# A change to a kernel

A Trainium2 kernel in raw Bass. Each change is traced through the code before it is run; then its result is given, and at the end why.

## The inputs

From the reference program:

~~~python
D_MODEL = 1024
BATCH = 1
SEQ = 512
DEPTH = 2
DEC_BATCH = 8
DEC_SEQ = 8
PAST_LEN = 256
PAGE_SIZE = 128
EPS = 1e-6
DN_HEADS = 4
DN_HEAD_DIM = 128
DN_WIDTH = DN_HEADS * DN_HEAD_DIM
CONV_WIDTH = 4
DN_CHUNK = 64
SWA_GROUPS = ((128, 1), (512, 4), (2048, 16))
N_SWA_GROUPS = len(SWA_GROUPS)
SWA_HEADS = 4
SWA_HEAD_DIM = 64
SWA_WIDTH = N_SWA_GROUPS * SWA_HEADS * SWA_HEAD_DIM
SWA_OUT = SWA_HEADS * SWA_HEAD_DIM
SWA_BLOCK = 128
ROPE_THETA = 10000.0
POOL_WINDOWS = (2, 4, 8, 16)
N_POOL_GROUPS = len(POOL_WINDOWS)
POOL_GROUP = 384
POOL_WIDTH = N_POOL_GROUPS * POOL_GROUP
POOL_BUF = max(POOL_WINDOWS) - 1
N_BRANCH = 3
IN_SIZES = (3 * DN_WIDTH, DN_WIDTH, DN_HEADS, DN_HEADS, 3 * SWA_WIDTH, POOL_WIDTH, N_BRANCH * D_MODEL)
IN_COLS = sum(IN_SIZES)
PEER_KEYS = 128
PEER_EXPERTS = PEER_KEYS * PEER_KEYS
PEER_HEADS = 8
PEER_TOPK = 16
PEER_DKEY = 256
PEER_BLOCK = 128
kernel_name = "hybrid_deltanet_dilated_pool_peer_step"
~~~

The reference program's inputs, by name, type and shape:

~~~text
x_prompt: float32 [1, 512, 1024]
x_sample: float32 [8, 8, 1024]
state_delta: float32 [2, 8, 4, 128, 128]
state_conv: float32 [2, 8, 3, 1536]
cache_win0: float32 [2, 8, 128, 2, 4, 64]
cache_win1: float32 [2, 8, 256, 2, 4, 64]
cache_win2: float32 [2, 8, 256, 2, 4, 64]
state_pool: float32 [2, 8, 15, 1536]
norm_mix: float32 [2, 1024]
w_in: float32 [2, 1024, 8968]
conv_w: float32 [2, 4, 1536]
a_log: float32 [2, 4]
dt_bias: float32 [2, 4]
dn_norm: float32 [2, 128]
w_pool: float32 [2, 4, 384, 384]
pool_scale: float32 [2, 1536]
w_branch: float32 [2, 2304, 1024]
w_out: float32 [2, 1024, 1024]
norm_ffn: float32 [2, 1024]
peer_query: float32 [2, 1024, 2048]
peer_subkeys: float32 [2, 2, 128, 128]
peer_up: float32 [2, 16384, 1024]
peer_down: float32 [2, 16384, 1024]
norm_final: float32 [1024]
~~~

## The kernel

This version passes the check below. Parts that the changes do not touch are left out, as marked.

~~~python
import itertools
import math
import numpy as np
from contextlib import ExitStack
import concourse.bass as bass
from concourse import mybir
F32 = mybir.dt.float32
U32 = mybir.dt.uint32
ALU = mybir.AluOpType
ACT = mybir.ActivationFunctionType
AX = mybir.AxisListType
D = 1024
DEPTH = 2
SEQ, NB, NT = 512, 8, 8
# ... lines 15 to 20 left out
SLOTS, SD = 4, 64
# ... lines 22 to 30 left out
KEYS, PH, TOPK = 128, 8, 16
EXPERTS = KEYS * KEYS
NQ = PH * 2
P = 128
TILES = 5
KT = D // P
NS = NB * NT
TOK = SEQ + NS
# ... lines 39 to 45 left out
def cols(n):
    return slice(n * P, n * P + ROWS[n])
# ... lines 48 to 103 left out
        self.loaded = make("loaded")
# ... lines 105 to 115 left out
        self.pe_c = make("pe_c")
        self.pe_d = make("pe_d")
        self.pe_e = make("pe_e")
        self.act_a = make("act_a")
        self.act_b = make("act_b")
        self.act_c = make("act_c")
        self.act_d = make("act_d")
        self.act_e = make("act_e")
# ... lines 124 to 135 left out
        self.normed = make("normed")
        self.turned = make("turned")
# ... lines 138 to 155 left out
        self.out_sum = experts("out_sum")
        self.x_added = experts("x_added")
        self.hT_a = experts("hT_a")
        self.hT_b = experts("hT_b")
        self.scored0 = experts("scored0")
# ... lines 161 to 179 left out
        self.pool_stored = keep("pool_stored")
# ... lines 181 to 190 left out
AT_MIX, AT_LATE, AT_WORK = 0, 8192, 16384
# ... lines 192 to 217 left out
def ident(g, rows=P):
    return table(g, "ident", rows)[:, 0:rows]
# ... lines 220 to 224 left out
    g.turn = 1 - g.turn
    g.s = g.sets[g.turn]
def clear_other_set(pool, g):
    for first, last in g.runs[1 - g.turn]:
        pool.sem_clear(range(first, last + 1))
def clear_single(pool, runs):
    for first, last in runs:
# ... lines 232 to 303 left out
        last = nc.tensor.matmul(part_b(g, u), weights(k), rhs(k)[:, HALF:TOK], start=k == 0, stop=k == nk - 1)
# ... lines 305 to 313 left out
def load_slabs(sp, g, ring, sources, ahead=0):
# ... lines 315 to 331 left out
def delta_stage(nc, g, t, o, l, slab):
# ... lines 333 to 338 left out
    ring = inner("ring", [P, 2, 4096])
# ... lines 340 to 506 left out
def delta_chunks(nc, g, t, o, l, zT, cc, vecs, ab, heads, gb, sb, slab):
# ... lines 508 to 513 left out
    qT = lambda n, h: cc[:, h, cols(n)]
# ... lines 515 to 530 left out
    turn = lambda unit: units.index(unit) % 2 if units.index(unit) >= wide else 0
# ... lines 532 to 540 left out
    with nc.Block() as block:
        @block.tensor
        def _(pe):
# ... lines 544 to 607 left out
            for k, step in enumerate(steps):
# ... lines 609 to 612 left out
                if k == TILES + 1:
                    pe.wait_ge(s.banks_read, TILES)
                    pe.wait_ge(s.act_c, TILES)
# ... lines 616 to 624 left out
        def _(act):
# ... lines 626 to 631 left out
            for u in range(BY_DVE, 2 * TILES):
                act.wait_ge(s.pe_e, u + 1)
                nc.scalar.copy(rows_from(u), g.ps[0:ROWS[u // 2], u % 2, :]).then_inc(s.act_e, 1)
            for k, step in enumerate(steps):
                if k < TILES:
# ... lines 637 to 642 left out
                    nc.scalar.activation(egr[:, (n % 2) * 512:(n % 2) * 512 + H * r].rearrange("p (h c) -> p h c", h=H),
                                         bank(2, P, r), ACT.Exp).then_inc(s.act_c, 1)
                for n, j in step:
                    if j:
# ... lines 647 to 649 left out
                        nc.scalar.copy(heads_of(mid, n), bank(mid_bank((n, j)), ROWS[n], ROWS[n])).then_inc(s.act_a, 1)
        @block.vector
        def _(dve):
# ... lines 653 to 659 left out
            for u in range(BY_DVE):
                dve.wait_ge(s.pe_e, u + 1)
# ... lines 662 to 677 left out
            def products(n):
                r = ROWS[n]
                dve.wait_ge(s.act_d, 2 * n + 2)
                dve.wait_ge(s.pe_d, n + 1)
# ... lines 682 to 685 left out
                dve.wait_ge(s.act_c, n + 1)
# ... lines 687 to 693 left out
                nc.vector.tensor_tensor(cc[:, 0:H, cols(n)], cc[:, 0:H, cols(n)], e, ALU.mult).then_inc(s.dve_c, 1)
# ... lines 695 to 763 left out
    with nc.Block() as block:
        @block.sync
        def _(sp):
            for h in range(H):
                sp.dma_start(st[:, h], layer(t["state_delta"], l)[:, h].rearrange("b d e -> d b e")).then_inc(s.loaded, 16)
# ... lines 769 to 775 left out
        def _(pe):
            def carried(n):
                pe.wait_ge(s.dve_b, n)
                pe.wait_ge(s.act_a, n + 1)
# ... lines 780 to 787 left out
            def states(n):
# ... lines 789 to 794 left out
                last.then_inc(s.pe_c, 1)
            def outputs(n):
                if n == 1:
                    pe.wait_ge(s.act_a, 4)
                if n >= 2:
                    pe.wait_ge(s.normed, n - 1)
# ... lines 801 to 805 left out
                last.then_inc(s.pe_d, 1)
            def turns(n):
                pe.wait_ge(s.normed, n + 1)
                if n:
                    pe.wait_ge(s.out_done, n)
                else:
                    pe.wait_ge(s.act_a, 5)
                for h in range(H):
                    last = nc.tensor.transpose(g.ps[:, 0, h * P:(h + 1) * P], rows_out[:, n % 2, h * HD:(h + 1) * HD], ident(g))
                last.then_inc(s.turned, 1)
# ... lines 816 to 822 left out
            def sample_carried():
                pe.wait_ge(s.loaded, 64)
                pe.wait_ge(s.act_a, 5)
# ... lines 826 to 846 left out
            def sample_squares():
                pe.wait_ge(s.act_c, 1)
                pe.wait_ge(s.dve_d, 3)
                nc.tensor.matmul(g.ps[:, 2, 0:H * NS], g.ones[:], sq, start=True, stop=True).then_inc(s.pe_e, 1)
# ... lines 851 to 858 left out
            for n in range(TILES):
# ... lines 860 to 867 left out
                if n >= 2:
                    pe.wait_ge(s.act_a, n - 1)
# ... lines 870 to 921 left out
        def _(act):
            link = Link(act, s.link_act)
            def turned_w(n):
                act.wait_ge(s.summed, n + 1)
                r = ROWS[n]
                nc.scalar.mul(wT[:, n * 512:n * 512 + H * r], g.ps[:, n % 2, 0:H * r], -1.0).then_inc(s.act_a, 1)
            def squares(n):
                act.wait_ge(s.pe_d, n + 1)
# ... lines 930 to 942 left out
            for half in range(2):
                nc.scalar.copy(carried_rows[:, half], g.ps[:, sample_bank[half], :]).then_inc(s.act_b, 1)
# ... lines 945 to 947 left out
            for half in range(2):
                nc.scalar.copy(query_rows[:, half], g.ps[:, sample_bank[half], :]).then_inc(s.act_b, 1)
            act.wait_ge(s.pe_b, 3)
            nc.scalar.copy(sample_new, bank(6, NS, HD)).then_inc(s.act_b, 1)
# ... lines 952 to 954 left out
            nc.scalar.activation(sq, g.ps[:, 7, 0:H * NS], ACT.Square).then_inc(s.act_c, 1)
# ... lines 956 to 960 left out
        def _(dve):
            link = Link(dve, s.link_dve)
            def new_values(n):
                dve.wait_ge(s.x_sum, n)
                dve.wait_ge(s.u_copied, n + 1)
                if n >= 3:
                    dve.wait_ge(s.pe_d, n - 1)
                nc.vector.tensor_tensor(vnew[:, n % 2], u_rows[:, n], bank(2, P, HD), ALU.add).then_inc(s.dve_d, 1)
            def next_state(n):
                dve.wait_ge(s.pe_c, n + 1)
                if n:
                    dve.wait_ge(s.pe_d, n)
# ... lines 973 to 987 left out
            def scaled(n):
                dve.wait_ge(s.rooted, n + 1)
                if n >= 2:
                    dve.wait_ge(s.turned, n - 1)
                nc.vector.tensor_tensor(rows_out[:, n % 2].rearrange("p (h e) -> p h e", h=H), bank(out_bank(n), P, HD),
                                        bc(mean[:, n], 2, HD), ALU.mult).then_inc(s.normed, 1)
            def gated(n):
                dve.wait_ge(s.turned, n + 1)
# ... lines 996 to 1021 left out
            dve.wait_ge(s.act_c, 1)
            nc.vector.tensor_tensor(g.oa[:, :, cols(4)], bank(7, P, NS), z_of(4), ALU.mult).then_inc(s.link_dve, 1)
# ... lines 1024 to 1029 left out
            dve.wait_ge(s.pe_e, 1)
# ... lines 1031 to 1045 left out
class Gates:
# ... lines 1047 to 1050 left out
        self.ring, self.out = sb("gate_ring", [P, GATE_RING, KT, P]), sb("gate_out", [P, GATE_OUT, TOK])
    def load(self, eng, i):
        j, b = divmod(i, 3)
        c = C_G + b * D + j * P
        eng.dma_start(self.ring[:, i % GATE_RING], self.w[:, :, c:c + P]).then_inc(self.g.s.gate_weights[i % GATE_RING], 16)
# ... lines 1056 to 1071 left out
    def copy(self, act, v, bank=7):
        g, s = self.g, self.g.s
        i, at = v // 2, v % 2 * HALF
        if v % 2 == 0 and (self.l or i >= GATE_OUT):
            act.wait_ge(s.gate_stored[i % GATE_OUT], 16 * (self.l * (GATE_UNITS // GATE_OUT) + i // GATE_OUT))
        act.wait_ge(s.gate_sum, self.l * 2 * GATE_UNITS + v + 1)
        self.nc.scalar.copy(self.out[:, i % GATE_OUT, at:at + HALF], g.ps[:, bank, 0:HALF]).then_inc(s.gate_copied, 1)
# ... lines 1079 to 1083 left out
def window_stage(nc, g, t, o, l, slots, slab):
    late, sb = g.space(AT_LATE), g.space(AT_WORK)
# ... lines 1086 to 1088 left out
    turned = sb.above()
# ... lines 1090 to 1099 left out
WB = 384
# ... lines 1101 to 1113 left out
def window_in(nc, g, t, o, l, slab, vals, vals_s, qkT, qkT_s, gates, sb):
    s = g.s
    ring = (slab, sb("ring", [P, KT, WB]))
# ... lines 1117 to 1122 left out
    turned = lambda n: qkT[:, :, cols(n)] if n < 4 else qkT_s
    with nc.Block() as block:
        @block.sync
        def _(sp):
            for i in range(1, 6):
                if i >= 2:
                    sp.wait_ge(s.slab_free, i - 1)
                sp.dma_start(ring[i % 2][:], window_slab(t, l, i)).then_inc((s.slab0, s.slab1)[i % 2], 16)
# ... lines 1131 to 1148 left out
        def _(pe):
            for i in range(6):
# ... lines 1151 to 1155 left out
                for n in range(TILES):
# ... lines 1157 to 1168 left out
                    if i == 5:
                        pe.wait_ge(s.dve_a, 2 * n + 2)
                        for j in range(3):
                            v = 3 * n + j
                            if v >= 4:
                                pe.wait_ge(s.act_c, v - 3)
# ... lines 1175 to 1183 left out
        def _(act):
            for i in range(6):
                for n in range(TILES):
# ... lines 1187 to 1189 left out
                    if n < 4:
                        nc.scalar.copy(dst, g.ps[0:r, u % 4, 0:WB]).then_inc(s.act_b, 1)
                    else:
                        nc.scalar.copy(dst[:, 0:WB // 2], g.ps[0:NS, u % 4, 0:WB // 2]).then_inc(s.link_act, 1)
                        nc.scalar.copy(dst[:, WB // 2:WB], g.ps[NS:P, u % 4, 0:WB // 2]).then_inc(s.act_b, 1)
                    if i == 5 and n == 0:
                        act.wait_ge(s.delta_stored, DELTA_STORES * (l + 1))
                    for j in range(3 if i == 5 else 0):
                        v = 3 * n + j
                        act.wait_ge(s.pe_b, v + 1)
                        nc.scalar.copy(turned(n)[:, 4 * j:4 * j + 4, :],
                                       g.ps[:, 4 + v % 4, :].rearrange("p (k c) -> p k c", k=4)[:, :, 0:ROWS[n]]).then_inc(s.act_c, 1)
# ... lines 1202 to 1214 left out
def window_prompt(nc, g, o, l, vals, vals_s, qkT, gates, caches, sb):
# ... lines 1216 to 1219 left out
    qT = lambda n, i, h: qkT[(h % 2) * SD:(h % 2 + 1) * SD, 2 * i + h // 2, cols(n)]
# ... lines 1221 to 1231 left out
    place = lambda a, i: (4, a * 256) if i == 0 else (2 * a + i - 1, 0)
# ... lines 1233 to 1244 left out
    with nc.Block() as block:
# ... lines 1246 to 1258 left out
        def _(pe):
            def scores(v):
# ... lines 1261 to 1264 left out
                for a, k in ((0, 0), (1, 1), (0, 1), (1, 2), (0, 2), (1, 0)):
                    i, m0, m = seg[k][0:3]
                    bank, at = place(a, i)
                    if (a, k) == (1, 0):
                        pe.wait_ge(s.pe_d, v + 1)
                    last = nc.tensor.matmul(g.ps[:, bank, at:at + m * P], qT(n, i, h0 + a), kTt(m0, m0 + m, i, h0 + a), start=True, stop=True)
                    if (a, k) == (0, 0):
                        last.then_inc(s.pe_d, 1)
                last.then_inc(s.pe_a, 1)
            def turn(u, q):
                m = min(4, len(tiles_of(units[u][0])) - 4 * q)
                if m <= 0:
                    return
                bank_free(pe, "quad", u, q)
                for j in range(4 * q, 4 * q + m):
                    last = nc.tensor.transpose(g.ps[:, shared_bank("quad", u, q), (j - 4 * q) * P:(j - 4 * q + 1) * P], sc[:, u % 2, j * P:(j + 1) * P], ident(g))
                last.then_inc(s.pe_b, 1)
# ... lines 1282 to 1295 left out
            def values(v):
# ... lines 1297 to 1305 left out
                last.then_inc(s.pe_c, 1)
# ... lines 1307 to 1310 left out
        def _(act):
            quad = 0
            def exps(u):
# ... lines 1314 to 1316 left out
                nc.scalar.activation(sc[:, u % 2, 0:w], sc[:, u % 2, 0:w], ACT.Exp, bias=stat[:, u % 2, 1:2], scale=SD ** -0.5,
                                     accum_out=stat[:, u % 2, 2:3]).then_inc(s.act_a, 1)
            exps(0)
            for u in range(len(units)):
# ... lines 1321 to 1324 left out
                if u >= 2:
                    act.wait_ge(s.pe_c, u // 2)
# ... lines 1327 to 1341 left out
        def _(dve):
# ... lines 1343 to 1358 left out
            def last(v):
                n, h0 = units[2 * v]
                dve.wait_ge(s.pe_c, v + 1)
                nc.vector.tensor_copy(g.ob[:, h0 // 2, cols(n)], g.ps[:, shared_bank("values", v, 0), 0:P]).then_inc(s.dve_c, 1)
            first(0)
            for u in range(len(units)):
                w = segments(units[u][0])[1]
                dve.wait_ge(s.act_a, u + 1)
# ... lines 1367 to 1384 left out
        self.keys = sb("kc", [P, KEY_RING, 5, 256])
# ... lines 1386 to 1399 left out
def window_samples(nc, g, t, l, vals_s, qkT_s, gates, caches, turned, low, high, slots):
# ... lines 1401 to 1411 left out
    with nc.Block() as block:
# ... lines 1413 to 1426 left out
        def _(pe):
            def keys(q):
                if q >= 2:
                    pe.wait_ge((s.act_a, s.dve_a)[q % 2], (q - 2) // 2 + 1)
                for e in range(4 * q, 4 * q + 4):
                    b, (j, pair) = e // 10, divmod(e % 10, 2)
                    if b >= KEY_RING and (e % 10 == 0 or e == 4 * q):
                        pe.wait_ge(key_rows[b % KEY_RING], 48 * (b // KEY_RING))
                    last = nc.tensor.transpose(g.ps[:, q % 2, (e % 4) * P:(e % 4 + 1) * P],
                                               caches.keys[:, b % KEY_RING, j, pair * P:(pair + 1) * P], ident(g))
                last.then_inc(s.pe_a, 1)
            def gate(i):
                gates.project(pe, first_gate + i, gate_bank(i), 1 if gate_bank(i - 1) != gate_bank(i) and i > 9 else 0)
            def scores(u):
                half, pair = S_UNITS[u]
                bank = score_bank(u)
                if pair == 0:
                    pe.wait_ge(s.act_a, 5 * (half + 1))
# ... lines 1445 to 1447 left out
                if u >= 2:
                    pe.wait_ge(s.act_c, u - 1)
# ... lines 1450 to 1461 left out
            def turn(u):
                half = S_UNITS[u][0]
                bank, own = score_bank(u), slice(half * S_OWN, (half + 1) * S_OWN)
                pe.wait_ge(s.dve_d, u + 1)
                for j in range(5):
                    nc.tensor.transpose(g.ps[:, bank + j // 4, (j % 4) * P:(j % 4 + 1) * P], sc[u % 2][:, j * P:(j + 1) * P], ident(g))
                for i in range(3):
                    last = nc.tensor.matmul(g.ps[own, bank + 1, (1 + i) * P:(2 + i) * P],
                                            sc[u % 2][:, S_CACHED + i * S_OWN:S_CACHED + (i + 1) * S_OWN], ident(g), start=True, stop=True)
                last.then_inc(s.pe_d, 1)
            def values(u):
                half, pair = S_UNITS[u]
                own = slice(half * S_OWN, (half + 1) * S_OWN)
                pe.wait_ge(s.act_c, u + 1)
# ... lines 1476 to 1487 left out
                last.then_inc(s.pe_e, 1)
# ... lines 1489 to 1526 left out
        def _(act):
            def keys(q):
                act.wait_ge(s.pe_a, q + 1)
                if q == 10:
                    act.wait_ge(s.pe_b, 2)
                nc.scalar.copy(key_group(q), g.ps[:, 0, :].rearrange("p (k c) -> p k c", k=4)).then_inc(s.act_a, 1)
# ... lines 1533 to 1538 left out
            def turned(u):
                act.wait_ge(s.pe_d, u + 1)
                if u >= 2:
                    act.wait_ge(s.pe_e, u - 1)
                nc.scalar.copy(pT[:, u % 2, 0:4], g.ps[:, score_bank(u), :].rearrange("p (k c) -> p k c", k=4)).then_inc(s.act_c, 1)
# ... lines 1544 to 1572 left out
        def _(dve):
            link = Link(dve, s.link_dve)
            def keys(q):
                dve.wait_ge(s.pe_a, q + 1)
                if q == 11:
                    dve.wait_ge(s.pe_b, 2)
                nc.vector.tensor_copy(key_group(q), g.ps[:, 1, :].rearrange("p (k c) -> p k c", k=4)).then_inc(s.dve_a, 1)
            def first(u):
                bank = score_bank(u)
                dve.wait_ge(s.pe_b, u + 1)
                if u >= 2:
                    dve.wait_ge(s.pe_d, u - 1)
# ... lines 1585 to 1594 left out
            def turned(u):
                half, bank = S_UNITS[u][0], score_bank(u) + 1
                own = slice(half * S_OWN, (half + 1) * S_OWN)
                dve.wait_ge(s.pe_d, u + 1)
                if u >= 2:
                    dve.wait_ge(s.pe_e, u - 1)
                nc.vector.tensor_copy(pT[:, u % 2, 4], g.ps[:, bank, 0:P]).then_inc(s.link_dve, 1)
                link.n += 1
                nc.vector.tensor_copy(pT[own, u % 2, 5:8], g.ps[own, bank, P:4 * P].rearrange("p (k c) -> p k c", k=3)).then_inc(s.dve_c, 1)
                dve.wait_ge(s.link_dve, link.n)
            def out(u):
                half, pair = S_UNITS[u]
                at = SEQ + half * S_OWN
                dve.wait_ge(s.pe_e, u + 1)
# ... lines 1609 to 1657 left out
def pool_stage(nc, g, t, o, l, oc, slots, merge, gates):
# ... lines 1659 to 1674 left out
    with nc.Block() as block:
        @block.sync
        def _(sp):
            sp.dma_start(old[:], layer(t["state_pool"], l).rearrange("b j c -> (b j) c")).then_inc(s.loaded, 16)
# ... lines 1679 to 1681 left out
            sp.dma_start(pool_s[:, 0:PBUF - NT], layer(t["state_pool"], l)[:, NT:PBUF]).then_inc(s.pool_stored, 16)
            sp.wait_ge(s.slab_free, 1)
            sp.dma_start(pool_slab(slots, 2), pool_weights(t, l, 2)).then_inc(s.slab1, 16)
            sp.wait_ge(s.pe_d, 6)
# ... lines 1686 to 1690 left out
            sp.wait_ge(s.pe_d, 12)
# ... lines 1692 to 1696 left out
        def _(pool):
# ... lines 1698 to 1704 left out
            for k in range(G):
                i = k % 2
                pool.wait_ge(s.dve_a, 6 * k + 6)
                if k >= 2:
                    pool.wait_ge(s.pe_c, k - 1)
# ... lines 1710 to 1713 left out
        def _(pe):
            def old_rows(k):
                gi = group(k)
                if k == 0:
                    pe.wait_ge(s.loaded, 16)
                elif k == 1:
                    pe.wait_ge(s.dve_b, 1)
                else:
                    pe.wait_ge(s.act_c, k - 1)
                for c in range(3):
                    last = nc.tensor.transpose(g.ps[:, 7, c * 120:(c + 1) * 120], old[:, (3 * gi + c) * P:(3 * gi + c + 1) * P],
                                               ident(g, 120))
                last.then_inc(s.pe_b, 1)
            def tails(k):
                pe.wait_ge(s.pool_a, 2 * k + 2)
                pe.wait_ge(s.dve_b, min(k + 2, G))
                for c in range(3):
                    last = nc.tensor.transpose(g.ps[0:PBUF + NS, 7, c * P:(c + 1) * P], tail[:, k % 2, c, :], ident(g))
                last.then_inc(s.pe_c, 1)
            def maps(k):
                pe.wait_ge(maps_in[k % 2], 16 * (k // 2 + 1))
                pe.wait_ge(s.dve_c, 3 * k + 3)
                for c in range(3):
                    for a in range(2):
# ... lines 1738 to 1743 left out
                        last.then_inc(s.pe_d, 1)
            def raw(p):
# ... lines 1746 to 1751 left out
                if p >= 2:
                    pe.wait_ge(s.act_a, p - 1)
                    pe.wait_ge(s.dve_a, 2 * (p - 1))
                for k in range(KT):
                    weights = w[:, k, (u % 4) * P:(u % 4 + 1) * P]
                    nc.tensor.matmul(bank_a(p), weights, g.hT[:, k, 0:HALF], start=k == 0, stop=k == KT - 1)
                    last = nc.tensor.matmul(bank_b(p), weights, g.hT[:, k, HALF:TOK], start=k == 0, stop=k == KT - 1)
# ... lines 1759 to 1777 left out
        def _(act):
            def raw(p):
# ... lines 1780 to 1784 left out
                nc.scalar.copy(ext[:, k % 2, c, PBUF:PBUF + HALF], bank_a(p)).then_inc(s.act_a, 1)
            def rows(k):
                gi = group(k)
                act.wait_ge(s.pe_c, k + 1)
                nc.scalar.copy(new[:, gi * PG:(gi + 1) * PG], g.ps[0:PBUF + NS, 7, 0:PG]).then_inc(s.act_c, 1)
            def scale(k):
                for c in range(3):
                    u = 3 * group(k) + c
                    for a in range(2):
                        m = 6 * k + 2 * c + a
                        act.wait_ge(s.pe_d, m + 1)
# ... lines 1796 to 1808 left out
        def _(dve):
# ... lines 1810 to 1823 left out
            def means(p):
                k, (gi, c) = p // 3, unit(p)
                w, e, d = POOLS[gi], ext[:, k % 2, c], diff[:, k % 2, c]
                dve.wait_ge(s.act_a, p + 1)
# ... lines 1828 to 1834 left out
                if k >= 2:
                    dve.wait_ge(s.pe_d, 6 * (k - 1))
# ... lines 1837 to 1855 left out
POOL_STORES = 16 * (2 + NB)
def store_pool(sp, g, o, l, new):
    sp.dma_start(layer(o["pool_p"], l)[0], new[0:PBUF]).then_inc(g.s.pool_stored, 16)
    for b in range(NB):
        sp.dma_start(layer(o["pool_s"], l)[b, PBUF - NT:], new[PBUF + b * NT:PBUF + (b + 1) * NT]).then_inc(g.s.pool_stored, 16)
BRANCHES = ((4, 0), (2, 4), (12, 6))
MERGE_RING = 3
class Merge:
# ... lines 1864 to 1876 left out
    def loaded(self, eng, j):
        uses = len(range(j % MERGE_RING, KT, MERGE_RING))
        eng.wait_ge(self.g.s.merge_in[j % MERGE_RING], 32 * (self.l * uses + j // MERGE_RING + 1))
class Output:
    ORDER = (4, 0, 1, 2, 3)
    def __init__(self, nc, g, t, l, oc, merge, rows, late):
        self.nc, self.g, self.l, self.merge, self.rows, self.late = nc, g, l, merge, rows, late
# ... lines 1884 to 1886 left out
        self.merged, self.w_out, self.term = sb("merged", [P, KT, TOK]), sb("w_out", [P, KT, D]), sb("term", [P, TOK])
        self.gam, self.junk, self.ss = sb("gam", [P, D]), sb("junk", [P, D]), sb("ss", [P, 8])
        self.columns = [(j, b) for j in range(KT) for b in range(3)]
        self.units = len(self.columns)
    def place(self, n):
        return self.ORDER.index(n)
    def added(self, n):
        return 2 * (self.place(n) + 1)
    def bank(self, n, i):
        return 7 if n == 4 else 4 + 2 * (n % 2) + i
    def sync(self, sp, store_state):
# ... lines 1898 to 1900 left out
        for j in range(MERGE_RING, KT):
# ... lines 1902 to 1904 left out
        sp.dma_start(self.gam[:], self.gamma.broadcast_to([P, D])).then_inc(s.loaded2, 16)
    def turn(self, pe, n):
        nc, g, s, v, r = self.nc, self.g, self.g.s, self.place(n), ROWS[n]
        pe.wait_ge(s.normed, v + 1)
# ... lines 1909 to 1918 stand in the diff
                merge.loaded(pe, j)
            if u >= 2:
                pe.wait_ge(s.branch_read, u - 1)
            nk, k0 = BRANCHES[b]
            for k in range(nk):
                w = merge.weights(j)[:, k0 + k, :]
                nc.tensor.matmul(g.ps[:, u % 2, 0:HALF], w, self.src[b][:, k, 0:HALF], start=k == 0, stop=k == nk - 1)
                last = nc.tensor.matmul(g.ps[:, 2 + u % 2, 0:HALF], w, self.src[b][:, k, HALF:TOK], start=k == 0, stop=k == nk - 1)
            last.then_inc(s.branch_sum, 1)
        pe.wait_ge(s.w_out_in, 16)
        pe.wait_ge(s.merged_done, KT)
        for v, n in enumerate(self.ORDER):
            if v >= 2:
                pe.wait_ge(s.x_added, 2 * (v - 1))
            if n == 4:
                for k in range(KT):
                    for i in range(2):
                        last = nc.tensor.matmul(g.ps[i * NS:(i + 1) * NS, self.bank(n, i), :], merged[:, k, cols(n)],
                                                w_out[:, k, i * 512:(i + 1) * 512], start=k == 0, stop=k == KT - 1)
                last.then_inc(s.out_sum, 2)
            else:
                for i in range(2):
                    for k in range(KT):
# ... lines 1942 to 1974 stand in the diff
            dve.wait_ge(s.branch_sum, u + 1)
            to, gt = (self.merged[:, j, :] if b == 0 else self.term[:]), self.merge.gate(j)[:, b]
            nc.vector.tensor_tensor(to[:, 0:HALF], gt[:, 0:HALF], g.ps[:, u % 2, 0:HALF], ALU.mult).then_inc(s.link_dve, 1)
            link.n += 1
            nc.vector.tensor_tensor(to[:, HALF:TOK], gt[:, HALF:TOK], g.ps[:, 2 + u % 2, 0:HALF], ALU.mult).then_inc(s.branch_read, 1)
            dve.wait_ge(s.branch_read, u + 1)
            if b:
                link(nc.vector.tensor_tensor(self.merged[:, j, :], self.merged[:, j, :], self.term[:], ALU.add))
            if b == 2:
# ... lines 1984 to 1989 stand in the diff
                at = i * NS if n == 4 else 0
                nc.vector.tensor_tensor(part, part, g.ps[at:at + r, self.bank(n, i), :], ALU.add).then_inc(s.x_added, 1)
# ... lines 1992 to 1999 stand in the diff
            nc.vector.scalar_tensor_tensor(out=self.rows[0:r, n, :], in0=g.x[0:r, n, :], scalar=root, in1=self.gam[0:r, :],
                                           op0=ALU.mult, op1=ALU.mult).then_inc(s.normed, 1)
        self.turned(dve, nc.vector.tensor_copy, self.ORDER[-1], 1)
class Late:
    def __init__(self, room):
        self.places = room[:].rearrange("p (i d) -> p i d", i=LATE)
        parts, at = [], 0
        for shape in ((KT, TOK), (3, KT, P), (2, P), (2, P)):
# ... lines 2008 to 2012 left out
        self.hT, self.ring, self.keys, self.keysT = parts
class Router:
    def __init__(self, nc, g, sb, sc, sc0, ids, gates):
        self.nc, self.g, self.sc, self.sc0, self.ids, self.gates = nc, g, sc, sc0, ids, gates
# ... lines 2017 to 2030 left out
    def part(self, dve, link, n, h, k):
        r, v, g = ROWS[n], self.nc.vector, self.g
        if k < 2:
            if n == 0:
                dve.wait_ge(g.s.scored0, 2 * h + k + 1)
            else:
                dve.wait_ge(g.s.scored, 2 * (2 * h + k + 1))
            data = self.sc0[0:r, h % 2, k] if n == 0 else self.sc[0:r, n - 1, 2 * h + k]
# ... lines 2039 to 2077 left out
HEADS = [(n, h) for h in range(PH) for n in range(TOGETHER)] + [(n, h) for n in range(TOGETHER, TILES) for h in range(PH)]
BY_GROUP = [(n, h * TOPK + c) for n, h in HEADS[:(TILES - 1) * PH] for c in range(0, TOPK, GROUP)]
BY_GROUP += [(TILES - 1, c) for c in range(0, COUNT[TILES - 1], GROUP)]
TILE_END = [max(i for i, (m, c) in enumerate(BY_GROUP) if m == n) for n in range(TILES)]
EARLY, LATE = 8, 4
# ... lines 2083 to 2088 stand in the diff
    return (EARLY + (q - EXTENDED)) % PLACES
PLACE = [place_of(q) for q in range(PAIRS)]
USES = [PLACE.count(i) for i in range(PLACES)]
LAST = [max([k for k in range(q) if PLACE[k] == PLACE[q]], default=-1) for q in range(PAIRS)]
TURN = [PLACE[:q].count(PLACE[q]) for q in range(PAIRS)]
def score_expert_stage(nc, g, t, l, rows, sc, sc0, ids, gates, router, late, w_q, out, sb, store_state):
# ... lines 2095 to 2097 left out
    early, qT = g.space(AT_WORK)("early", [P, EARLY, 2 * D]), sb("qT", [P, 2, TOK])
    dot, gel, weight = (sb(name, [P, 2, GROUP]) for name in ("dot", "gel", "weight"))
    diag = sb("diag", [P, DIAGS, P])
    place = lambda q: early[:, PLACE[q]] if PLACE[q] < EARLY else late.places[:, PLACE[q] - EARLY]
    unit_ring = (s.slab0, s.slab1, s.map0)
# ... lines 2103 to 2116 left out
    with nc.Block() as block:
        @block.sync
        def _(sp):
# ... lines 2120 to 2122 left out
            sp.dma_start(late.keys[:], layer(t["peer_subkeys"], l).rearrange("s k d -> k s d")).then_inc(s.loaded, 16)
            for u in range(NQ):
                if u >= Q_RING:
                    sp.wait_ge(s.pe_a, asked(u - Q_RING))
                sp.dma_start(late.ring[:, u % Q_RING], w_q(u)).then_inc(unit_ring[u % Q_RING], 16)
            sp.wait_ge(s.normed, 1)
# ... lines 2129 to 2134 left out
        def _(pool):
            clear_other_set(pool, g)
            for i, (n, c0) in enumerate(BY_GROUP):
                if n == TILES - 1 and c0 == 0:
                    pool.wait_ge(s.doubled, 48)
                elif n < TILES - 1 and c0 % TOPK == 0:
# ... lines 2141 to 2146 stand in the diff
                        pool.wait_ge(s.downs_done, LAST[q] + 1)
                    pool.indirect_dma_start(place(q), None, table_rows,
                                            bass.IndirectOffsetOnAxis(ap=ids[:, n, c:c + 1], axis=0)).then_inc(s.pair[PLACE[q]], 16)
# ... lines 2150 to 2156 stand in the diff
                    router.normalise(dve, link, *opened[-1])
# ... lines 2158 to 2166 stand in the diff
                for k in range(GROUP):
                    q = i * GROUP + k
                    up = place(q)[:, 0:D]
                    dve.wait_ge(s.pair[PLACE[q]], landed(q))
                    nc.vector.scalar_tensor_tensor(out=up, in0=up, scalar=1.0, in1=rows[:, n, :], op0=ALU.mult,
                                                   op1=ALU.mult, accum_out=dot[:, i % 2, k:k + 1]).then_inc(s.dots_done, 1)
                if i in slots:
                    route(*slots[i])
# ... lines 2175 to 2182 left out
        @block.scalar
        def _(act):
            def query(i):
                u, a = halves[i]
                act.wait_ge(s.pe_a, i + 1)
# ... lines 2188 to 2196 stand in the diff
                    if u >= 4:
                        act.wait_ge(s.routed, TOGETHER * (u // 2 - 2) + 1)
                    nc.scalar.copy(sc0[:, u // 2 % 2, u % 2, :], g.ps[:, 6, 0:P]).then_inc(s.scored0, 1)
                nc.scalar.copy(sc[:, 0:3, u, :], g.ps[:, 6, P:].rearrange("p (n k) -> p n k", n=3)).then_inc(s.scored, 1)
                nc.scalar.copy(sc[0:NS, 3, u, :], g.ps[0:NS, 7, 0:P]).then_inc(s.scored, 1)
            def copy_x(n):
# ... lines 2203 to 2217 stand in the diff
            scores(0)
            scores(1)
            for u in (2, 3):
                query(2 * u)
# ... lines 2222 to 2225 left out
            for i, (n, c0) in enumerate(BY_GROUP):
# ... lines 2227 to 2233 left out
                for k in range(GROUP):
# ... lines 2235 to 2237 left out
                    nc.scalar.activation(diag[:, q % DIAGS, 0:ROWS[n]], table(g, "ident" if ROWS[n] == P else "ident2"), ACT.Copy,
# ... lines 2239 to 2250 left out
        def _(pe):
            def query(i):
                u, a = halves[i]
                if a == 0:
                    pe.wait_ge(unit_ring[u % Q_RING], 16 * (u // Q_RING + 1))
                if i >= 2:
                    pe.wait_ge(s.act_a, i - 1)
                for k in range(KT):
# ... lines 2259 to 2267 stand in the diff
                    pe.wait_ge(s.scored, 2 * u)
                pe.wait_ge(s.scored0, max(u, 2))
                for n in range(1 if u < 2 else 0, TILES):
# ... lines 2271 to 2292 stand in the diff
            query(3)
            scores(0)
            scores(1)
            for u in (2, 3):
# ... lines 2297 to 2300 left out
            for i, (n, c0) in enumerate(BY_GROUP):
                r = ROWS[n]
                if c0 == 0:
                    if n >= 2:
                        pe.wait_ge(s.x_copied, n - 1)
                    for m in range(2):
                        nc.tensor.matmul(g.ps[0:r, 2 * (n % 2) + m, :], ident(g, r), g.x[0:r, n, m * 512:(m + 1) * 512],
# ... lines 2308 to 2314 left out
                for k in range(GROUP):
                    q = i * GROUP + k
                    pe.wait_ge(s.diagonal, q + 1)
                    for m in range(2):
                        ins = nc.tensor.matmul(g.ps[0:r, 2 * (n % 2) + m, :], diag[:, q % DIAGS, 0:r],
                                               place(q)[:, D + m * 512:D + (m + 1) * 512], start=False, stop=c0 + k == COUNT[n] - 1)
# ... lines 2321 to 2325 left out
def build(nc, t, o):
    with ExitStack() as ctx:
        g = State()
        sb = lambda name, shape, dt=F32: ctx.enter_context(nc.sbuf_tensor(fresh(name), shape, dt))
# ... lines 2330 to 2355 left out
        g.sets, g.runs, g.turn = [made for made, _ in pairs], [runs for _, runs in pairs], 0
# ... lines 2357 to 2361 left out
        g.before = sb("before", [P, 1])
# ... lines 2363 to 2365 left out
        g.ps = ctx.enter_context(nc.psum_tensor("ps", [P, 8, 512], F32))
        with nc.Block() as block:
            @block.sync
            def _(sp):
                sp.dma_start(g.consts[:], t["consts"]).then_inc(s.loaded, 16)
                sp.dma_start(g.x[:, 0:4, :], t["x_prompt"][0].rearrange("(n p) d -> p n d", p=P)).then_inc(s.loaded, 16)
                sp.dma_start(g.x[0:NS, 4, :], t["x_sample"].rearrange("b t d -> (b t) d")).then_inc(s.loaded, 16)
                sp.wait_ge(s.loaded, 48)
# ... lines 2374 to 2379 left out
        for l in range(DEPTH):
            mix = g.space(AT_MIX)
            g.hT = mix("hT", [P, KT, TOK])
            g.oa, g.ob = mix("oa", [P, H, TOK]), mix("ob", [P, 2, TOK])
            slab = g.space(AT_SLAB)("slab", [P, KT, WB])
# ... lines 2385 to 2392 left out
            sc, sc0 = g.space(AT_MIX)("sc", [P, TILES - 1, NQ, KEYS]), ffn("sc", [P, 2, 2, KEYS])
            router = Router(nc, g, ffn, sc, sc0, ids, gates)
            late = Late(g.space(AT_LATE)("late", [P, LATE * 2 * D]))
            w_q = lambda u: rows_of(layer(t["peer_query"], l))[:, :, u * P:(u + 1) * P]
            out = Output(nc, g, t, l, oc, merge, rows, late)
            score_expert_stage(nc, g, t, l, rows, sc, sc0, ids, gates, router, late, w_q, out, ffn, lambda sp: store_pool(sp, g, o, l, new))
# ... lines 2399 to 2433 left out
~~~

## The check

Each version is built for the chip and then run in the instruction-level simulator with its race detector on. The run must end, and the outputs must be finite and agree with the reference within bounds. A version can fail by a data race, a semaphore race, a deadlock, NaN or inf, wrong values, a read of memory that it has not written, or a refusal by the build. The simulator fills memory that was never written with NaN and refuses most reads of bytes that still belong to an earlier tile.

## Change 1, to the kernel above

~~~diff
--- before.py
+++ after.py
@@ -1909,10 +1909,14 @@
         if v >= 2:
             pe.wait_ge(s.hT_a, v - 1)
             pe.wait_ge(s.hT_b, v - 1)
+        if n == 1:
+            pe.wait_ge(s.act_c, 1)
+        if n == 2:
+            pe.wait_ge(s.scored0, 2)
         for k in range(KT):
             last = nc.tensor.transpose(g.ps[:, 2 * (v % 2) + k // 4, (k % 4) * P:(k % 4) * P + r], self.rows[0:r, n, k * P:(k + 1) * P], ident(g, r))
         last.then_inc(s.turned, 1)
-    def tensor(self, pe, keys):
+    def tensor(self, pe, first_queries, first_scores):
         nc, g, s, merge, merged, w_out = self.nc, self.g, self.g.s, self.merge, self.merged, self.w_out
         for u, (j, b) in enumerate(self.columns):
             if b == 0:
@@ -1942,33 +1946,37 @@
                         last = nc.tensor.matmul(g.ps[:, self.bank(n, i), :], merged[:, k, cols(n)], w_out[:, k, i * 512:(i + 1) * 512],
                                                 start=k == 0, stop=k == KT - 1)
                     last.then_inc(s.out_sum, 1)
-            if n == 3:
-                keys()
-            if v:
-                self.turn(pe, self.ORDER[v - 1])
+                    if i == 0:
+                        self.turn(pe, self.ORDER[v - 1])
+                        if n == 2:
+                            first_scores()
+            if n == 1:
+                first_queries()
     def turned(self, eng, copy, n, half):
         g, s, v = self.g, self.g.s, self.place(n)
         eng.wait_ge(s.turned, v + 1)
         copy(self.late.hT[:, 4 * half:4 * half + 4, cols(n)],
              g.ps[:, 2 * (v % 2) + half, :].rearrange("p (k c) -> p k c", k=4)[:, :, 0:ROWS[n]]).then_inc((s.hT_a, s.hT_b)[half], 1)
-    def scalar(self, act, keys):
+    def scalar(self, act, first_queries, first_scores):
         nc, g, s = self.nc, self.g, self.g.s
         for j in range(KT):
             self.merge.loaded(act, j)
             nc.scalar.activation(self.merge.gate(j), self.merge.gate(j), ACT.Sigmoid).then_inc(s.gate_open, 1)
         for v, n in enumerate(self.ORDER):
             r = ROWS[n]
+            if v:
+                self.turned(act, nc.scalar.copy, self.ORDER[v - 1], 0)
+            if n == 2:
+                first_scores()
             act.wait_ge(s.x_added, 2 * v + 2)
             if v:
                 act.wait_ge(s.squared, v)
             nc.scalar.activation(self.junk[0:r], g.x[0:r, n, :], ACT.Square, accum_out=self.ss[0:r, n:n + 1]).then_inc(s.squared, 1)
-            if n == 3:
-                keys()
-            if v:
-                self.turned(act, nc.scalar.copy, self.ORDER[v - 1], 0)
             act.wait_ge(s.mean_in, v + 1)
             nc.scalar.activation(self.ss[0:r, n:n + 1], self.ss[0:r, n:n + 1], ACT.Sqrt).then_inc(s.rooted, 1)
-    def vector(self, dve, link):
+            if n == 1:
+                first_queries()
+    def vector(self, dve, link, first_route):
         nc, g, s = self.nc, self.g, self.g.s
         for u, (j, b) in enumerate(self.columns):
             dve.wait_ge(s.gate_open, j + 1)
@@ -1984,6 +1992,10 @@
                 dve.sem_inc(s.merged_done, 1)
         for v, n in enumerate(self.ORDER):
             r, root = ROWS[n], self.ss[0:ROWS[n], n:n + 1]
+            if v:
+                self.turned(dve, nc.vector.tensor_copy, self.ORDER[v - 1], 1)
+            if n == 2:
+                first_route()
             for i in range(2):
                 part = g.x[0:r, n, i * 512:(i + 1) * 512]
                 dve.wait_ge(s.out_sum, 2 * v + (2 if n == 4 else i + 1))
@@ -1992,8 +2004,6 @@
             dve.wait_ge(s.squared, v + 1)
             link(nc.vector.tensor_scalar(root, root, 1.0 / D, EPS, ALU.mult, ALU.add))
             nc.vector.reciprocal(root, root).then_inc(s.mean_in, 1)
-            if v:
-                self.turned(dve, nc.vector.tensor_copy, self.ORDER[v - 1], 1)
             dve.wait_ge(s.rooted, v + 1)
             if v == 0:
                 dve.wait_ge(s.loaded2, 16)
@@ -2083,6 +2093,7 @@
 PLACES = EARLY + LATE
 EXTENDED = 25 * EARLY
 Q_RING = 3
+NORM_PLACE = 6
 def place_of(q):
     if q < EXTENDED:
         return q % EARLY
@@ -2141,6 +2152,10 @@
                     pool.wait_ge(s.routed, HEADS.index((n, c0 // TOPK)) + 1)
                 for k in range(GROUP):
                     q, c = i * GROUP + k, c0 + k
+                    if q == 0:
+                        pool.wait_ge(s.out_sum, 2 * TILES)
+                    if q == NORM_PLACE:
+                        pool.wait_ge(s.normed, TILES)
                     if q == EXTENDED:
                         pool.wait_ge(s.pe_b, NQ)
                     if LAST[q] >= 0:
@@ -2150,7 +2165,6 @@
         @block.vector
         def _(dve):
             link = Link(dve, s.link_dve)
-            out.vector(dve, link)
             opened = []
             def route(n, h, k):
                 if k == 0 and (n, h) != (0, 0):
@@ -2158,9 +2172,11 @@
                 router.part(dve, link, n, h, k)
                 if k == 3:
                     opened.append((n, h))
-            dve.wait_ge(s.pool_stored, (l + 1) * POOL_STORES)
-            for k in range(4):
-                route(0, 0, k)
+            def first_route():
+                dve.wait_ge(s.pool_stored, (l + 1) * POOL_STORES)
+                for k in range(4):
+                    route(0, 0, k)
+            out.vector(dve, link, first_route)
             for i, (n, c0) in enumerate(BY_GROUP):
                 if (n, c0) == (TILES - 1, 0):
                     dve.wait_ge(s.doubled, 48)
@@ -2188,9 +2204,17 @@
                 if u >= 2:
                     act.wait_ge(s.pe_b, u - 1)
                 nc.scalar.copy(qT[:, u % 2, a * HALF:(a + 1) * HALF], g.ps[:, 4 + i % 2, 0:HALF]).then_inc(s.act_a, 1)
-            def first_scores(u):
-                act.wait_ge(s.pe_d, u + 1)
-                nc.scalar.copy(sc0[:, 0, u, :], g.ps[:, 6 + u, 0:P]).then_inc(s.scored0, 1)
+            def first_queries():
+                act.wait_ge(s.pool_stored, (l + 1) * POOL_STORES)
+                act.wait_ge(s.pe_c, 1)
+                nc.scalar.copy(late.keysT[:], g.ps[:, 0, 0:2 * P].rearrange("p (i k) -> p i k", i=2)).then_inc(s.act_c, 1)
+                for u in range(2):
+                    act.wait_ge(s.pe_e, u + 1)
+                    nc.scalar.copy(qT[:, u, cols(0)], g.ps[:, 2 + u, 0:P]).then_inc(s.act_e, 1)
+            def first_scores():
+                for u in range(2):
+                    act.wait_ge(s.pe_d, u + 1)
+                    nc.scalar.copy(sc0[:, 0, u, :], g.ps[:, 2 + u, 0:P]).then_inc(s.scored0, 1)
             def scores(u):
                 act.wait_ge(s.pe_b, u + 1)
                 if u >= 2:
@@ -2203,15 +2227,9 @@
                 act.wait_ge(s.summed, n + 1)
                 r = ROWS[n]
                 nc.scalar.copy(g.x[0:r, n, :].rearrange("p (a c) -> p a c", a=2), g.ps[0:r, 2 * (n % 2):2 * (n % 2) + 2, :]).then_inc(s.x_copied, 1)
-            def keys():
-                act.wait_ge(s.pe_c, 1)
-                nc.scalar.copy(late.keysT[:], g.ps[:, 5, 0:2 * P].rearrange("p (i k) -> p i k", i=2)).then_inc(s.act_c, 1)
-            out.scalar(act, keys)
-            act.wait_ge(s.pool_stored, (l + 1) * POOL_STORES)
+            out.scalar(act, first_queries, first_scores)
             query(0)
             query(1)
-            first_scores(0)
-            first_scores(1)
             out.turned(act, nc.scalar.copy, 3, 0)
             query(2)
             query(3)
@@ -2259,9 +2277,23 @@
                     last = nc.tensor.matmul(g.ps[:, 4 + i % 2, 0:HALF], late.ring[:, u % Q_RING, k, :],
                                             late.hT[:, k, a * HALF:(a + 1) * HALF], start=k == 0, stop=k == KT - 1)
                 last.then_inc(s.pe_a, 1)
-            def first_scores(u):
-                pe.wait_ge(s.act_a, u + 1)
-                nc.tensor.matmul(g.ps[:, 6 + u, 0:P], qT[:, u, cols(0)], late.keysT[:, u, :], start=True, stop=True).then_inc(s.pe_d, 1)
+            def first_queries():
+                pe.wait_ge(s.loaded, 16)
+                for i in range(2):
+                    last = nc.tensor.transpose(g.ps[:, 0, i * P:(i + 1) * P], late.keys[:, i, :], ident(g))
+                last.then_inc(s.pe_c, 1)
+                pe.wait_ge(s.hT_a, out.place(0) + 1)
+                pe.wait_ge(s.hT_b, out.place(0) + 1)
+                for u in range(2):
+                    pe.wait_ge(unit_ring[u], 16)
+                    for k in range(KT):
+                        last = nc.tensor.matmul(g.ps[:, 2 + u, 0:P], late.ring[:, u, k, :], late.hT[:, k, cols(0)], start=k == 0, stop=k == KT - 1)
+                    last.then_inc(s.pe_e, 1)
+            def first_scores():
+                pe.wait_ge(s.act_c, 1)
+                for u in range(2):
+                    pe.wait_ge(s.act_e, u + 1)
+                    nc.tensor.matmul(g.ps[:, 2 + u, 0:P], qT[:, u, cols(0)], late.keysT[:, u, :], start=True, stop=True).then_inc(s.pe_d, 1)
             def scores(u):
                 pe.wait_ge(s.act_a, asked(u))
                 if u:
@@ -2271,22 +2303,14 @@
                     last = nc.tensor.matmul(g.ps[0:ROWS[n], 6 + n // 4, (n % 4) * P:(n % 4 + 1) * P], qT[:, u % 2, cols(n)],
                                             late.keysT[:, u % 2, :], start=True, stop=True)
                 last.then_inc(s.pe_b, 1)
-            def keys():
-                pe.wait_ge(s.loaded, 16)
-                pe.wait_ge(s.x_added, out.added(2))
-                for i in range(2):
-                    last = nc.tensor.transpose(g.ps[:, 5, i * P:(i + 1) * P], late.keys[:, i, :], ident(g))
-                last.then_inc(s.pe_c, 1)
-            out.tensor(pe, keys)
+            out.tensor(pe, first_queries, first_scores)
+            pe.wait_ge(s.x_added, out.added(2))
             pe.wait_ge(s.hT_a, out.place(2) + 1)
             pe.wait_ge(s.hT_b, out.place(2) + 1)
             query(0)
-            pe.wait_ge(s.act_c, 1)
             query(1)
+            out.turn(pe, 3)
             pe.wait_ge(s.x_added, out.added(3))
-            first_scores(0)
-            first_scores(1)
-            out.turn(pe, 3)
             pe.wait_ge(s.hT_a, TILES)
             pe.wait_ge(s.hT_b, TILES)
             query(2)
~~~

### Trace

1. The diff in order.
 - `turn`: adds `act_c >= 1` for n=1 and `scored0 >= 2` for n=2.
 - `tensor`: `turn(ORDER[v-1])` moves between the two output halves. `first_scores` runs after it at n=2, and `first_queries` runs at the end of n=1.
 - `scalar`: `turned` moves to the top of a trip, `first_scores` runs at n=2, `first_queries` ends n=1, and `keys()` goes.
 - `vector`: `turned` moves to the top, and `first_route` runs at n=2.
 - Pool: q=0 waits `out_sum` 10 and q=6 waits `normed` 5.
 - ACT and PE helpers: keys move from bank 5 to bank 0. Tile-0 queries and scores use banks 2 and 3 with `pe_e`, `act_e`, `pe_d`.
 - Tail: `x_added >= 8` moves out of `keys`, the `act_c` wait goes, and `turn(3)` precedes the `x_added` 10 wait.

2. Bank map. ORDER is 4,0,1,2,3. Output banks: n=4 uses 7, n=0 uses 4/5, n=1 uses 6/7, n=2 uses 4/5, n=3 uses 6/7. Turns: 4 uses 0/1, 0 uses 2/3, 1 uses 0/1, 2 uses 2/3, 3 uses 0/1.

3. First trips, looking for a cycle.
 - PE v=0 raises `out_sum` to 2. DVE adds (`x_added` 2), and ACT squares and roots, giving `normed` 1.
 - PE v=1 writes bank 4 (`out_sum` 3), then turn(4) waits `normed` 1, then bank 5 (`out_sum` 4).
 - DVE v=1 first waits `turned` 1 and then `out_sum` 3 and 4. PE reaches turn(4) without needing anything from DVE's v=1 trip, so no cycle forms. ACT also takes `turned` 1 first, then `x_added` 4.
 - v=2: PE waits `x_added` 2, writes bank 6, turn(0) on `normed` 2, then bank 7, `out_sum` 6. Bank 7's n=4 data was consumed by `x_added` 2.

4. PE `first_queries` transposes keys into bank 0 before its hT waits. Could ACT still be reading bank 0 for tile 4? That read is `turned(4, half 0)`, issued at the top of ACT's v=1 trip. The same trip's Sqrt raises `rooted` to 2, DVE's `normed` 2 needs that, and PE's turn(0) needs `normed` 2. The remaining link is that Sqrt completion covers the earlier ACT copy. The Trainium skill's PSUM material makes that queue strict FIFO, though its ScalarE material also says back-to-back ACTIVATEs overlap by about 93 ns. Here the Sqrt additionally waits for `mean_in` 2, after Square and two DVE instructions. The passing columns loop uses the same kind of cover on DVE: its first multiply reads `u % 2` and PE waits only for the second's `branch_read`. The chain reaches the new write, with this FIFO link as its weakest part.

5. Remaining operands of `first_queries`. PE waits `hT_a` and `hT_b` for `place(0)+1 = 2`. ACT and DVE raise these at the top of v=2 after `turned` 2. They cover both the tile-0 columns of `late.hT` and the reads of banks 2/3 that the query matmuls overwrite. Weights are `late.ring[:, 0]` and `[:, 1]`, guarded by `unit_ring` 16 each. `sp` issues units 0 to 2 without `pe_a`. Lines 2120 to 2122 are left out, so any earlier sync wait is unseen.

6. ACT `first_queries` waits `pool_stored`, `pe_c` 1, copies bank 0 and raises `act_c`. It then copies bank 2 at `pe_e` 1 and bank 3 at `pe_e` 2. PE does not need ACT's `first_queries` before issuing those. Could `pool_stored` be late? `store_state` is handed to `Output.sync`. The previous version already needed it before the first `act_a`, hence before the later query-ring refills could proceed. The visible dependency does not point back to the new calls.

7. v=3, n=2. PE waits `x_added` 4 and writes bank 4. turn(1) waits `normed` 3, both hT counts 1, and `act_c` 1, so bank 0 is free of keys. Scores wait `act_e` 1 and then 2 before overwriting banks 2 and 3, after ACT read each. ACT takes `turned` 3, then copies scores at `pe_d` 1 and 2, raising `scored0` to 2. DVE copies bank 1, then routes from `sc0`. PE's bank-5 output does not wait for routing. DVE later receives `out_sum` 7 and 8.

8. v=4, n=3. PE waits `x_added` 6, so bank 6/7 data of n=1 is consumed. turn(2) waits `normed` 4, hT counts 2 and `scored0` 2, so banks 2/3 no longer hold scores being read. The second half makes `out_sum` 10. ACT and DVE handle `turned` 4 before their sums, so hT counts reach 4.

9. Tail. Removed waits: `x_added` 8 reappears before query(0), covering banks 4/5. The old `act_c` guard protected bank 5 from key readers, and keys are now in bank 0. PE waits hT counts 4 and queries in banks 4 and 5. turn(3) waits `normed` 5 and hT counts 3, covering banks 0/1. ACT gets `pe_a` 1 and 2 before `turned(3)`, so PE's `hT_a` 5 can arrive. Scores in banks 6/7 come after `x_added` 10.

10. Does query(0) overwrite tile-0 `qT` while PE reads it? ACT has already waited `pe_d` 2 in `first_scores`, so those PE reads are complete. `keysT` is read only after `act_c`. Ring refills wait for `pe_a`, later than the first queries in PE order.

11. Early gathers. `early` has 8 places of 2048 floats. `merged` takes 8*576 = 4608 floats and `w_out` 8192, together 12800. Six places end at 12288, inside that pair if it starts the work area; its base at lines 1884 to 1886 is left out. `out_sum` 10 ends all PE reads of these. Place 6 covers the tail of `w_out`, `term` and part of `gam`. Place 7 reaches the rest with `junk` and `ss`. q=6 waits `normed` 5, after the last read of `gam` and `ss`, and later gathers issue behind it. `routed` can now rise before the outputs end, and these two waits supply what program order gave before.

12. Router scratch and `sc0` are now live beside Output's buffers. Their space construction is left out, so overlap cannot be formed. `pool_stored` still precedes ACT's `qT` and DVE's routing. Whether `experts(...)` shares a semaphore with `pe_e` or `act_e` is in omitted lines, and no printed line in this stage uses either name otherwise.

13. Weighing: the riskiest new access is the keys transpose into bank 0. It is closed by turn(0)'s `pe.wait_ge(s.normed, v + 1)` through `rooted` and ACT order. The other bank reuses have direct waits, and the walk through five tiles finds no cycle. The forecast is a pass, with residual risk in hidden space and semaphore definitions.

Verdict before the run: it passes the check (chance of passing: 77 in 100).

### Result

The version passed the check. It also gave the right result on a Trainium2 chip.

## Why change 1 passed

A near version failed with a data race:

~~~text
RaceCondition: Single-core race (core 0)
WRITE(early_1_6110) without proper synchronization with prior op READ(merged_1_6104) which is PE instruction #3027, but this WRITE is only synchronized with PE instructions through #3026. The current op is SDMA packets on SWDGE queue 0 (qPoolDynamic) engines 0,1,2,3,4,5,6,7,8,9,10,11,12,13,14,15 (#51 on engine 0).
Prior Instruction I-16375 :  PE Matmult out=[dt.float32@ps_set+2560:[[4096, 128], [1, 512]]] in=[dt.float32@w_out_1_6105_set+512:[[8192, 128], [1, 512]], dt.float32@merged_1_6104_set+256:[[4608, 128], [1, 128]]] start_tensor_calc=True stop_tensor_calc=False tile_size=(128, 128) tile_position=(0, 0) 
[cut]
~~~

From that version to this one:

~~~diff
--- before.py
+++ after.py
@@ -2094,4 +2094,5 @@
 EXTENDED = 25 * EARLY
 Q_RING = 3
+NORM_PLACE = 6
 def place_of(q):
     if q < EXTENDED:
@@ -2152,4 +2153,8 @@
                 for k in range(GROUP):
                     q, c = i * GROUP + k, c0 + k
+                    if q == 0:
+                        pool.wait_ge(s.out_sum, 2 * TILES)
+                    if q == NORM_PLACE:
+                        pool.wait_ge(s.normed, TILES)
                     if q == EXTENDED:
                         pool.wait_ge(s.pe_b, NQ)
~~~

The easiest place to break is the gathers into `early`, which shares space with Output's `merged` and `w_out`. Before the change, `out.vector` ran to its end before `route(0, 0, k)`. The `routed` wait of a gather therefore implied finished outputs. Now `first_route` runs at n=2, before DVE waits for that tile's `out_sum`.

The near version lacks exactly the two Pool waits. Its message names a gather writing `early_1_6110` against a PE read of `merged_1_6104`. The offsets decode as follows: `ps` +2560 is bank 5, `merged` +256 is tile 2 at k=0, and `w_out` +512 is the second half. That is the first matmul after `first_scores`, PE #3027. The ordering reached only #3026, likely the second score matmul, through `pe_d`, `scored0` and `routed`.

`pool.wait_ge(s.out_sum, 2 * TILES)` at q=0 waits for 10, so every output matmul has completed. `pool.wait_ge(s.normed, TILES)` at q=6 covers `gam`, `junk` and `ss`, which lie in places 6 and 7 if `merged` starts at the base of `early`. No run removes that wait alone (not run).

The rule comes from the message and the code: inside one Block, a write to bytes that another engine read needs a wait that covers the last reader of the old bytes.

The trace in hindsight. The forecast was right. Step 11 decided it. Its sums recount: 4608 + 8192 = 12800 floats, six places end at 12288, and `out_sum` 10 is 2 + 4 * 2. It states that the two waits "supply what program order gave before", which the near version's message confirms for `out_sum`.

Step 13 ranks the keys transpose as the riskiest access, while the near run shows the gathers were the place that broke.

Steps 5, 6, 11 and 12 rest partly on left-out lines: earlier sync waits, `store_state`, the base of `merged`, the router's space and the semaphore definitions. The pass settles these doubts for the simulator, along with the FIFO link of step 4. The correct chip run shows right output there, not the absence of every race.

To carry over. When work that raises a release semaphore moves ahead of other work on its engine, list every consumer of that semaphore and the memory it overwrites. Check that another wait covers the last readers that program order used to cover.
